# A change to a kernel

A Trainium2 kernel in raw Bass. Each change is traced through the code before it is run; then its result is given, and at the end why.

## The inputs

From the reference program:

~~~python
D_MODEL = 1024
BATCH = 1
SEQ = 512
DEPTH = 2
DEC_BATCH = 8
DEC_SEQ = 1
PAST_LEN = 256
PAGE_SIZE = 128
N_PAGES = PAST_LEN // PAGE_SIZE
HEAD_DIM = 64
W_A = D_MODEL // 2
W_B = D_MODEL - W_A
H_A = W_A // HEAD_DIM
H_B = W_B // HEAD_DIM
H_IDX = 4
D_IDX = 64
TOPK_MAX = 256
D_FF = 4 * D_MODEL
ROPE_THETA = 10000.0
EPS = 1e-6
Q_BLOCK = 128
RET_CHUNK = 128
COL_SIZES = (W_A, W_A, W_A, H_IDX * D_IDX, D_IDX, H_IDX, W_B, W_B, W_B, W_B)
N_IN = sum(COL_SIZES)
kernel_name = "hymba_dsa_retention_decoder_step"
F32 = jnp.float32
_drawn_inputs = setup_inputs
def setup_inputs(seed: int = 0) -> dict:
    key = jax.random.key(seed)
    ks = jax.random.split(key, 20)
    used = DEC_BATCH * N_PAGES
    n_pool = used + max(1, used // 4)
    nrm = jax.random.normal
    def gain(k, shape):
        return 1.0 + 0.05 * nrm(k, shape, F32)
    page_table = jax.random.permutation(ks[0], n_pool)[:used].reshape(DEC_BATCH, N_PAGES).astype(jnp.int32)
    return {
        "x_prompt": nrm(ks[1], (BATCH, SEQ, D_MODEL), F32),
        "x_sample": nrm(ks[2], (DEC_BATCH, DEC_SEQ, D_MODEL), F32),
        "cache_k": nrm(ks[3], (DEPTH, n_pool, PAGE_SIZE, H_A, HEAD_DIM), F32),
        "cache_v": nrm(ks[4], (DEPTH, n_pool, PAGE_SIZE, H_A, HEAD_DIM), F32),
        "cache_kidx": nrm(ks[5], (DEPTH, n_pool, PAGE_SIZE, D_IDX), F32),
        "state_ret": nrm(ks[6], (DEPTH, DEC_BATCH, H_B, HEAD_DIM, HEAD_DIM), F32),
        "page_table": page_table,
        "w_in": nrm(ks[7], (DEPTH, D_MODEL, N_IN), F32) * D_MODEL ** -0.5,
        "w_out": nrm(ks[8], (DEPTH, D_MODEL, D_MODEL), F32) * D_MODEL ** -0.5,
        "g_ret": gain(ks[9], (DEPTH, W_B)),
        "g_mix_pre": gain(ks[10], (DEPTH, D_MODEL)),
        "g_mix_post": gain(ks[11], (DEPTH, D_MODEL)),
        "g_ffn_pre": gain(ks[12], (DEPTH, D_MODEL)),
        "g_ffn_post": gain(ks[13], (DEPTH, D_MODEL)),
        "w_up": nrm(ks[14], (DEPTH, D_MODEL, D_FF), F32) * D_MODEL ** -0.5,
        "w_down": nrm(ks[15], (DEPTH, D_FF, D_MODEL), F32) * D_FF ** -0.5,
    }
def setup_inputs(seed=0):
    import zlib
    import numpy as np
    out = dict(_drawn_inputs(seed))
    spreads = {}
    factors = {}
    for name, (base, spread) in spreads.items():
        noise = np.random.default_rng([zlib.crc32(name.encode()), seed]).standard_normal(out[name].shape)
        drawn = base * np.exp(spread * noise) if base else spread * noise
        out[name] = __import__('jax').numpy.asarray(drawn.astype(out[name].dtype))
    for name, factor in factors.items():
        out[name] = (out[name] * factor).astype(out[name].dtype)
    return out
~~~

## The kernel

This version passes the check below. Parts that the changes do not touch are left out, as marked.

~~~python
import numpy as np
import concourse.bass as bass
from concourse import mybir
from contextlib import ExitStack
F32 = mybir.dt.float32
I32 = mybir.dt.int32
ALU = mybir.AluOpType
ACT = mybir.ActivationFunctionType
AX_X = mybir.AxisListType.X
D = 1024
DEPTH = 2
SEQ = 512
# ... lines 13 to 17 left out
HD = 64
NH = 8
NI = 4
FF = 4 * D
P = 128
# ... lines 23 to 26 left out
NT = SEQ // P
TILES = NT + 1
TOPK_P = min(256, SEQ // 4)
TOPK_S = min(256, L // 4)
W = 512
W_IDX = NI * HD + HD + NI
# ... lines 33 to 44 left out
P_SLOTS = 4
# ... lines 46 to 48 left out
MARK = -3e38
ATT_SCALE = HD ** -0.5
def rows(t):
    return P if t < NT else NB
def token_cols(t):
    return slice(t * P, t * P + rows(t))
# ... lines 55 to 136 left out
PER_LAYER = dict(
    proj_done=40, tok_mm=2, tr_mm=19, ts_mm=3, dot_mm=12, sdot_mm=1, wm_mm=1, ssc_mm=1, cache_used=16,
    vrep_mm=1, spt_mm=1, att_mm=32, pt_mm=32, pv_mm=32, as_mm=1, ra_mm=8, su_mm=4, o_mm=4, bt_mm=5, mt_done=16,
    stat_mm=6, st_mm=168, tok_std=6, proj_read=40, tr_read=19, ts_read=3, dot_read=12, srelu_done=1,
    wm_ready=1, sp_exp=2, vrep_ready=2, spt_ready=1, p_exp=32, pt_ready=32, as_read=1, blk_read=4, gate_exp=5,
    gstd_ready=5, bt_read=5, sq_ready=64, wo_read=16, std_ready=6, h_ready=32, p1_ready=24, c11_act=20, f11_ready=16,
    f22_ready=16, f21_ready=16, f12_ready=16, rtok_ready=2, rope_done=25, wx_ready=1, comb_done=12, bias_ready=3,
    ssc_read=1, sbias_ready=1, smx_ready=2, sp_ready=2, om_ready=2, att_read=32, p_ready=32, gate_ready=5,
# ... lines 145 to 164 left out
    def up(sem):
        n[sem.num] = n.get(sem.num, 0) + 1
        return n[sem.num]
    return n, up
def build(nc, x, w_idx, w_all, gains, g_first, g_ret, cache_k, cache_v, cache_ki, state, pages, tab_cos, tab_sin,
# ... lines 170 to 172 left out
    with ctx:
        def sb(name, shape, dt=F32):
            return ctx.enter_context(nc.sbuf_tensor(name, shape, dt))
        x_feat = sb("x_feat", [P, KD, TOK])
        h_feat = sb("h_feat", [P, KD, TOK])
        mix = sb("mix", [P, KD, TOK])
        wring = [sb(f"wring{i}", [P, UNIT]) for i in range(SLOTS)]
        BIG = 4 * TILES * W + 3 * 4 * SEQ
        FFT, SUM_AT, SUM_SET = (KD + FT) * TOK, BIG + 2368, 1024
        arena = sb("arena", [P, BIG + CSLOTS * 4 * L + 3 * W + 256 + 384 + 512])
        big = arena[:, 0:BIG]
        osb = big[:, 0:KD * TOK].rearrange("p (j n) -> p j n", n=TOK)
        ff = big[:, KD * TOK:(FT + KD) * TOK].rearrange("p (j n) -> p j n", n=TOK)
        TW = 2 * WIDE + SEQ // 2
        def sums_of(a, at, n):
            v = a[:, at:at + n * TW].rearrange("p (j n) -> p j n", n=TW)
            return v[:, :, 0:WIDE], v[:, :, WIDE:2 * WIDE], v[:, :, 2 * WIDE:TW]
        ft2, ft3, ft4 = sums_of(arena, FFT, FT // 2)
        at = [0]
        def part(size, **kw):
            at[0] += size
            return big[:, at[0] - size:at[0]].rearrange("p (t n) -> p t n", **kw)
        kT = part(4 * SEQ, n=SEQ)
        zr = [part(TILES * W, n=W) for _ in range(2)]
        v_tok = part(TILES * W, n=W)
        gate = part(TILES * W, n=W)
        qT = part(4 * SEQ, n=SEQ)
        kbd = part(NT * W, n=W)
        mix_flat = mix.rearrange("p j n -> p (j n)")
        ht2, ht3, ht4 = sums_of(mix_flat, 0, KD // 2)
        p1_more = sb("p1_more", [P, EARLY - P1_SLOTS, WIDE])
        p1_more_flat = p1_more.rearrange("p i n -> p (i n)")
        qiT = kbd[:, 0:2, :]
        kdup = sb("kdup", [P, NT, P])
        wi = sb("wi", [P, TILES, NI])
        causal_bias = sb("causal_bias", [P, P])
        CACHE = CSLOTS * 4 * L
        sel_bias = arena[:, BIG + CACHE + 3 * W:BIG + CACHE + 3 * W + 256 + 384 + 512]
        masks = [causal_bias[:, 0:P], sel_bias[:, 0:256], sel_bias[:, 256:640], sel_bias[:, 640:1152]]
        top8 = sb("top8", [P, 8])
        s_sbw = [sb(f"s_sb{i}", [P, TOK]) for i in range(2)]
        s_sb = [a[:, 0:W] for a in s_sbw]
        p_sbw = [sb(f"p_sb{i}", [P, TOK]) for i in range(2)]
        p_sb = [a[:, 0:W] for a in p_sbw] + [p1_more_flat[:, i * W:(i + 1) * W] for i in range(P_SLOTS - 2)]
        pt_sbw = [sb("pt_sb0", [P, TOK]), sb("pt_sb1", [P, 2 * WIDE])]
        pt_sb = [a[:, 0:W] for a in pt_sbw]
        temps = arena[:, BIG + CACHE:BIG + CACHE + 3 * W]
        sqr = [pt_sbw[1][:, i * WIDE:(i + 1) * WIDE] for i in range(2)]
        attm = temps[:, 0:NH * P].rearrange("p (h n) -> p h n", n=P)
        qTd = temps[:, NH * P:NH * P + 4 * P].rearrange("p (h n) -> p h n", n=P)
        raw = [temps[:, i * W:(i + 1) * W] for i in range(3)]
        rt = p_sb
        s_bd = sb("s_bd", [P, 4, P])
        s_tmp = s_sb[0][:, 0:4 * HD].rearrange("p (h d) -> p h d", d=HD)
        mx = sb("mx", [P, 2]); neg_mx = sb("neg_mx", [P, 2])
        rsum = sb("rsum", [P, 2]); rinv = sb("rinv", [P, 2])
        gn_mu = sb("gn_mu", [P, TILES, NH]); gn_var = sb("gn_var", [P, TILES, NH])
        ssum, std, upd = pt_sbw[0], s_sbw[0], s_sbw[1]
        rstd_post, rstd_ffn = p_sbw[0], sb("rstd_ffn", [P, TOK])
        u2s = [std[:, 0:WIDE], p_sbw[1][:, 0:WIDE]]
        u3s = [upd[:, 0:WIDE], rstd_ffn[:, 0:WIDE]]
        p1s = sb("p1s", [P, P1_SLOTS, WIDE])
        p1_flat = p1s.rearrange("p i n -> p (i n)")
        rope_tmp = osq = rstd_ffn[:, 0:W]
        std_tok = sb("std_tok", [P, TILES])
        rtok = sb("rtok", [P, 3, TILES])
        gate_flat = gate.rearrange("p t n -> p (t n)")
        kit = gate_flat[0:HD, 0:NB * L].rearrange("p (b k) -> p b k", k=L)
        qis = sb("qis", [HD, NB, 32])
        wx = sb("wx", [NB, 2, P]); wm = sb("wm", [P, 2, NB])
        rs = p1_flat[:, 0:2 * L].rearrange("p (g k) -> p g k", k=L)
        works = p1_flat[0:NB, 2 * L:3 * L]; bias_s = p1_flat[0:NB, 3 * L:4 * L]
        tops = sb("tops", [NB, 8])
        qs = sb("qs", [P, NB, P]); kTs = sb("kTs", [P, 4, NB])
        caches = arena[:, BIG:BIG + CACHE]
        cring = [caches[:, i * 4 * L:(i + 1) * 4 * L] for i in range(CSLOTS)]
        st = caches[:, 0:2048]
        ps_s = rs
        mxs = sb("mxs", [P, 2]); nms = sb("nms", [P, 2]); sms = sb("sms", [P, 2]); ris = sb("ris", [P, 2])
        vrep = gate[:, 0:2, :]
        pts = gate[:, 2, :].rearrange("p (i n) -> p i n", n=P)
        qr = sb("qr", [P, 32]); kr = sb("kr", [P, 32]); vr = sb("vr", [P, HD])
        op = sb("op", [P, HD]); op2 = caches[0:NB, 2048:3072].rearrange("p (h j e) -> p h j e", h=NH, j=2); o_s = s_sb[1][0:NB]
        gcol = sb("gcol", [P, 4, KD]); gfirst = sb("gfirst", [P, KD]); gret = sb("gret", [P, W])
        cosT = sb("cosT", [P, TILES, HD]); sinT = sb("sinT", [P, TILES, HD])
        dm = sb("dm", [P, NH, P]); kdec = sb("kdec", [P, NH]); qdec = sb("qdec", [P, 4, P])
        cdec = sb("cdec", [P, 4]); gam = sb("gam", [P, 1])
        idn = sb("idn", [P, P]); exps = sb("exps", [NB, 2, P]); sel = sb("sel", [P, 2, NB])
        dg = sb("dg", [P, NH]); ones = sb("ones", [P, P]); eps = sb("eps", [P, 1])
        pg = sb("pg", [1, NB * NPAGES], I32)
        ps = ctx.enter_context(nc.psum_tensor("ps", [P, 8, 512], F32))
        per_layer = {}
        def sem(name):
            s = ctx.enter_context(nc.semaphore(name))
            if name in PER_LAYER:
                per_layer[s.num] = PER_LAYER[name]
            return s
        const_in = sem("const_in"); tabs_in = sem("tabs_in"); zeroed = sem("zeroed"); y_out = sem("y_out")
        x_in = [sem(f"x_in{i}") for i in range(len(X_CUTS) - 1)]
        gfirst_in = sem("gfirst_in")
# ... lines 273 to 324 left out
        att_mm = sem("att_mm")
        att_read = sem("att_read")
        p_exp = sem("p_exp")
# ... lines 328 to 380 left out
        dve_step = sem("dve_step")
# ... lines 382 to 401 left out
        def past(s):
            return now[0] * per_layer.get(s.num, 0)
# ... lines 404 to 512 left out
        def _(pe):
# ... lines 514 to 596 left out
            heads = [(i * HD, (i + 1) * HD) for i in range(NI + 1)]
# ... lines 598 to 607 left out
            def beside_q(i, k):
                if (i, k) == (0, KD - 1):
# ... lines 610 to 613 left out
                    for c0, c1 in [(0, P), (P, 2 * P), (2 * P, 2 * P + HD)]:
                        transpose_group(zr[0], c0, c1)
                    transpose_sample(zr[0], heads)
                if 1 <= i <= 3 and k % 4 == 1:
                    j = 4 * (i - 1) + k // 2
                    b, h = 1 + j // NI, j % NI
# ... lines 620 to 634 left out
            def beside_k(i, k):
# ... lines 636 to 646 left out
                if (i, k) == (1, KD - 1):
                    pe.wait_ge(rope_done, past(rope_done) + 2 * TILES)
                    pe.wait_ge(dot_read, past(dot_read) + 3 * NI)
                    transpose_group(zr[1], *pairs[0])
                    transpose_group(zr[1], *pairs[1])
                    transpose_sample(zr[1], pairs)
                if (i, k) in ((2, 1), (2, 3)):
                    transpose_group(zr[1], *pairs[2 + k // 2])
            def beside_v(i, k):
                if (i, k) == (1, KD - 1):
                    pe.wait_ge(rope_done, past(rope_done) + 3 * TILES)
                    pe.wait_ge(ts_read, past(ts_read) + 2)
                    transpose_group(zr[0], *pairs[0])
                    transpose_group(zr[0], *pairs[1])
                    transpose_sample(zr[0], pairs)
                if (i, k) in ((2, 1), (2, 3)):
                    transpose_group(zr[0], *pairs[2 + k // 2])
# ... lines 664 to 679 left out
            def attend(i):
# ... lines 681 to 695 left out
                if i < NT * NH and i % 2 == 0:
# ... lines 697 to 699 left out
                    else:
                        pe.wait_ge(att_read, past(att_read) + i)
                    for e in range(2):
                        rr = slice(e * HD, (e + 1) * HD)
                        mm(ps[:, 4 + e, 0:(b + 1) * P], qT[rr, h // 2, b * P:(b + 1) * P], kT[rr, h // 2, 0:(b + 1) * P],
                           start=True, stop=True).then_inc(att_mm, 1)
                if 3 <= i < NT * NH + 3:
# ... lines 707 to 712 left out
                    for m in range(j // NH + 1):
                        last = nc.tensor.transpose(ps[:, 2 + j % 2, m * P:(m + 1) * P], p_sb[j % P_SLOTS][:, m * P:(m + 1) * P], idn[:])
# ... lines 715 to 794 left out
            def chunk_turn(t):
# ... lines 796 to 798 left out
                r = rows(t)
                for h in range(4):
                    last = nc.tensor.transpose(ps[:, 3, h * r:(h + 1) * r], zr[1][0:r, t, h * P:(h + 1) * P], idn[0:r, 0:r])
                last.then_inc(bt_mm, 1)
            def beside_vb(i, k):
                if i == 0 and k % 2:
                    if k == 1:
                        pe.wait_ge(rope_done, past(rope_done) + 5 * TILES)
                        pe.wait_ge(att_read, past(att_read) + NT * NH)
                    transpose_group(zr[1], *pairs[k // 2])
                if i == 1 and k < 4:
                    transpose_group(zr[0], *pairs[k])
# ... lines 811 to 942 left out
        def _(act):
# ... lines 944 to 948 left out
            for k in range(KD):
                act.wait_ge(x_in[cut_of(X_CUTS, k)], 16)
                nc.scalar.activation(h_feat[:, k, :], x_feat[:, k, :], ACT.Copy, scale=gfirst[:, k:k + 1]).then_inc(first_h, 1)
# ... lines 952 to 994 left out
            def next_input(h, k):
                act.wait_ge(x_ready, past(x_ready) + (2 + h) * KD + k + 1)
                nc.scalar.activation(h_feat[:, k, HALVES[h]], x_feat[:, k, HALVES[h]], ACT.Copy,
                                     scale=gcol[:, 3, k:k + 1]).then_inc(h_ready, 1)
            def next_square(h, k):
                square(5, h, k, x_feat[:, k, HALVES[h]])
            def normed(norm, h, k, n):
                act.wait_ge(x_ready, past(x_ready) + n)
                nc.scalar.activation(h_feat[:, k, HALVES[h]], x_feat[:, k, HALVES[h]], ACT.Copy,
                                     scale=gcol[:, 1, k:k + 1]).then_inc(h_ready, 1)
                square(norm, h, k, x_feat[:, k, HALVES[h]])
            def evacuate(c, i):
                t = tile_order(c)[i]
                n, r = c * TILES + i, rows(t)
# ... lines 1009 to 1015 left out
                else:
# ... lines 1017 to 1019 left out
                    dst, sc = raw[m % 3][0:r, 0:(W if c else W_IDX - NI)], (1 if c == 5 else 0)
                pieces = sample_cols(c) if t == NT else [(0, W if c else W_IDX)]
                for g, (c0, c1) in enumerate(pieces):
                    rr, end = slice(32 * g, 32 * g + r), (W if c else W_IDX - NI)
                    if c1 > end:
                        nc.scalar.activation(wi[0:r, t, :], ps[rr, proj_bank(n), end - c0:c1 - c0], ACT.Copy,
                                             scale=rtok[rr, 2, t:t + 1]).then_inc(act_step, 1)
                        act.wait_ge(act_step, up(act_step))
                        c1 = end
                    done = proj_read if g == len(pieces) - 1 else act_step
                    nc.scalar.activation(dst[:, c0:c1], ps[rr, proj_bank(n), 0:c1 - c0], ACT.Copy,
                                         scale=rtok[rr, sc, t:t + 1]).then_inc(done, 1)
                    act.wait_ge(done, up(done))
                if c == 6:
                    if t >= 3:
                        act.wait_ge(gate_ready, past(gate_ready) + t - 2)
                    elif t == 0:
                        act.wait_ge(rope_done, past(rope_done) + 5 * TILES)
                    nc.scalar.activation(raw[t % 3][0:r], gate[0:r, t, :], ACT.Exp, scale=-1.0).then_inc(gate_exp, 1)
                    act.wait_ge(gate_exp, up(gate_exp))
            def take_groups(dsts):
                for d in dsts:
                    act.wait_ge(tr_mm, counts.get(tr_read.num, 0) + 1)
                    src = ps[:, 4 + (counts.get(tr_read.num, 0) - past(tr_read)) % 2, :]
                    if d is kdup:
                        keys = src[0:HD].rearrange("p (b n) -> p b n", n=P)
                        nc.scalar.activation(kdup[0:HD], keys, ACT.Copy).then_inc(act_step, 1)
                        act.wait_ge(act_step, up(act_step))
                        nc.scalar.activation(kdup[HD:P], keys, ACT.Copy).then_inc(tr_read, 1)
                        act.wait_ge(tr_read, up(tr_read))
                    else:
                        nc.scalar.activation(d, src, ACT.Copy).then_inc(tr_read, 1)
                        act.wait_ge(tr_read, up(tr_read))
            def attend(i):
                if i >= 12 and (i - 12) % NH == 0:
                    block_out((i - 12) // NH)
                if 3 <= i < NT * NH + 3:
                    j = i - 3
                    act.wait_ge(pt_mm, past(pt_mm) + j + 1)
                    if j >= 2:
                        act.wait_ge(pv_mm, past(pv_mm) + j - 1)
                    n = (j // NH + 1) * P
                    nc.scalar.activation(pt_sb[j % 2][:, 0:n], ps[:, 2 + j % 2, 0:n], ACT.Copy).then_inc(pt_ready, 1)
                    act.wait_ge(pt_ready, up(pt_ready))
                if i < NT * NH:
                    n = (i // NH + 1) * P
                    act.wait_ge(att_read, past(att_read) + i + 1)
                    nc.scalar.activation(p_sb[i % P_SLOTS][:, 0:n], s_sb[i % 2][:, 0:n], ACT.Exp,
                                         bias=neg_mx[:, i % 2:i % 2 + 1], scale=ATT_SCALE,
                                         accum_out=rsum[:, i % 2:i % 2 + 1]).then_inc(p_exp, 1)
                    act.wait_ge(p_exp, up(p_exp))
            def block_out(b):
                act.wait_ge(pv_mm, past(pv_mm) + NH * (b + 1))
                nc.scalar.activation(mix[:, 0:4, b * P:(b + 1) * P], ps[:, 6 + b % 2, :].rearrange("p (h n) -> p h n", h=4),
                                     ACT.Copy).then_inc(blk_read, 1)
                act.wait_ge(blk_read, up(blk_read))
            def gn_root(t):
                act.wait_ge(gvar_ready, past(gvar_ready) + t + 1)
                r = rows(t)
                nc.scalar.activation(gn_var[0:r, t, :], gn_var[0:r, t, :], ACT.Sqrt, bias=eps[0:r], scale=1.0 / HD).then_inc(gstd_ready, 1)
                act.wait_ge(gstd_ready, up(gstd_ready))
            def turned(t):
                act.wait_ge(bt_mm, past(bt_mm) + t + 1)
                r = rows(t)
                nc.scalar.activation(mix[:, 4:8, token_cols(t)], ps[:, 3, 0:4 * r].rearrange("p (h n) -> p h n", h=4),
                                     ACT.Copy).then_inc(bt_read, 1)
                act.wait_ge(bt_read, up(bt_read))
            def take_item(n):
                kind, m, h, u = ITEMS[n]
                act.wait_ge(mt_done, past(mt_done) + n + 1)
                bank = ps[:, item_bank(n), 0:span(h)]
                square(2, h, m, bank)
                nc.scalar.activation(osb[:, m, HALVES[h]], bank, ACT.Copy, scale=gcol[:, 0, m:m + 1]).then_inc(wo_read, 1)
                act.wait_ge(wo_read, up(wo_read))
            def keep_p1(q):
                act.wait_ge(st_mm, past(st_mm) + product_number(q, 1))
                if q >= EARLY:
                    act.wait_ge(u3_ready, past(u3_ready) + q - P1_SLOTS + 1)
                nc.scalar.activation(p1_at(q)[:, 0:SEQ // 2], ps[:, BANKS[q]["X"], 0:SEQ // 2], ACT.Copy).then_inc(p1_ready, 1)
                act.wait_ge(p1_ready, up(p1_ready))
            def take_c11(q):
                m, h = quad(q, "11")
                act.wait_ge(st_mm, past(st_mm) + product_number(q, 2))
                src = ps[:, BANKS[q]["X"], 0:SEQ // 2]
                if STAGES[q][0] == "up":
                    f = ff[:, m, HALVES[h]]
                    nc.scalar.activation(f, src, ACT.Relu).then_inc(c11_act, 1)
                    act.wait_ge(c11_act, up(c11_act))
                    nc.scalar.activation(f, f, ACT.Square).then_inc(f11_ready, 1)
                    act.wait_ge(f11_ready, up(f11_ready))
                else:
                    nc.scalar.activation(osb[:, m, HALVES[h]], src, ACT.Copy).then_inc(c11_act, 1)
                    act.wait_ge(c11_act, up(c11_act))
            def relu_square(q, which, summed, done):
                m, h = quad(q, which)
# ... lines 1115 to 1124 left out
            for l in range(DEPTH):
# ... lines 1126 to 1136 left out
                nc.scalar.activation(qis[:, :, 0:NI], ps[0:HD, 7, 0:NI * NB].rearrange("p (h b) -> p b h", b=NB), ACT.Copy).then_inc(act_step, 1)
                act.wait_ge(act_step, up(act_step))
                nc.scalar.activation(kit[:, :, PAST], ps[0:HD, 7, NI * NB:(NI + 1) * NB], ACT.Copy).then_inc(ts_read, 1)
                act.wait_ge(ts_read, up(ts_read))
                act.dma_start(ki_out[bass.ds(l, 1)].rearrange("a (t p) n -> p (a t) n", p=P), zr[0][:, 0:NT, NI * HD:(NI + 1) * HD]).then_inc(out_ki, 16)
                act.dma_start(kis_out[bass.ds(l, 1)].rearrange("a p n -> (a p) n"), zr[0][0:NB, NT, NI * HD:(NI + 1) * HD]).then_inc(out_ki, 16)
                for j in range(3 * NI):
                    b = 1 + j // NI
# ... lines 1145 to 1147 left out
                    nc.scalar.activation(s_sb[j % 2][:, 0:(b + 1) * P], ps[:, 4 + j % 2, 0:(b + 1) * P], ACT.Relu).then_inc(dot_read, 1)
# ... lines 1149 to 1175 left out
                act.dma_start(k_out[bass.ds(l, 1)].rearrange("a (t p) n -> p (a t) n", p=P), zr[0][:, 0:NT, :]).then_inc(out_k, 16)
                act.dma_start(ks_out[bass.ds(l, 1)].rearrange("a p n -> (a p) n"), zr[0][0:NB, NT, :]).then_inc(out_k, 16)
                evacuate(3, 2)
                evacuate(3, 3)
                for g in range(2):
                    act.wait_ge(smx_ready, past(smx_ready) + g + 1)
                    nc.scalar.activation(ps_s[:, g, :], ps[:, 2 + g, 0:L], ACT.Exp, bias=nms[:, g:g + 1],
                                         scale=ATT_SCALE, accum_out=sms[:, g:g + 1]).then_inc(sp_exp, 1)
# ... lines 1184 to 1212 left out
                zq = zr[1][0:NB, NT, :].rearrange("b (r d) -> b r d", d=32)
                zk = zr[0][0:NB, NT, :].rearrange("b (r d) -> b r d", d=32)
# ... lines 1215 to 1339 left out
                    next_input(1, 3)
                    now[0] = l + 1
                    evacuate(0, 0)
                    now[0] = l
                    next_input(1, 4)
                    next_square(1, 1)
                    next_input(1, 5)
                    now[0] = l + 1
                    evacuate(0, 1)
                    now[0] = l
                    next_input(1, 6)
                    next_square(1, 2)
                    next_input(1, 7)
                    for k in range(3, KD):
                        next_square(1, k)
                    now[0] = l + 1
                    token_roots(1)
                    now[0] = l
                act.wait_ge(out_ki, past(out_ki) + 32)
                act.wait_ge(out_r, past(out_r) + 48)
        @block.vector
        def _(dve):
            v = nc.vector
            v.memset(ones[:], 1.0 / D)
            v.memset(eps[:], EPS)
            for k in range(1, KD):
                dve.wait_ge(first_sq, k + 1)
                if k >= 2:
                    dve.wait_ge(first_sum, k - 1)
                v.tensor_tensor(ssum[:], ssum[:], (pt_sbw[1][:, 0:TOK], p_sbw[1])[k % 2][:], ALU.add).then_inc(first_sum, 1)
            dve.wait_ge(first_sum, KD - 1)
            v.memset(std_tok[:], 1.0)
            v.memset(s_bd[:], 0.0)
            v.memset(qis[:], 0.0)
            v.memset(qs[:], 0.0)
            v.memset(wx[:], 0.0)
            dve.drain().then_inc(zeroed, 1)
            dve.wait_ge(zeroed, 1)
            counts, up = counter()
            def inverse(h, dst):
                dve.wait_ge(std_ready, counts.get(rstd_ready.num, 0) + 1)
# ... lines 1381 to 1386 stand in the diff
                a = raw[(j * TILES + t) % 3][0:r, 0:nh * HD].rearrange("p (h d) -> p h d", d=HD)
                zt = z[0:r, t, 0:nh * HD]
                t2 = rope_tmp[0:r, 0:nh * HD].rearrange("p (h d) -> p h d", d=HD)
                cs = cosT[0:r, t:t + 1, :].to_broadcast([r, nh, HD])
                sn = sinT[0:r, t:t + 1, :].to_broadcast([r, nh, HD])
                v.tensor_tensor(zt.rearrange("p (h d) -> p h d", d=HD), a, cs, ALU.mult).then_inc(dve_step, 1)
                dve.wait_ge(dve_step, up(dve_step))
                v.tensor_tensor(t2[:, :, 0:32], a[:, :, 32:64], sn[:, :, 0:32], ALU.mult).then_inc(dve_step, 1)
# ... lines 1395 to 1400 stand in the diff
                b, h = 1 + j // NI, j % NI
                dve.wait_ge(dot_read, past(dot_read) + j + 1)
                r = s_sb[j % 2][:, 0:(b + 1) * P]
                if h == 0:
                    v.tensor_scalar(sc[b], r, wi[:, b, 0:1], None, ALU.mult).then_inc(comb_done, 1)
                    dve.wait_ge(comb_done, up(comb_done))
                else:
                    v.scalar_tensor_tensor(sc[b], r, wi[:, b, h:h + 1], sc[b], ALU.mult, ALU.add).then_inc(comb_done, 1)
                    dve.wait_ge(comb_done, up(comb_done))
                if h == NI - 1:
                    v.tensor_tensor(sc[b][:, b * P:(b + 1) * P], sc[b][:, b * P:(b + 1) * P], causal_bias[:], ALU.add).then_inc(dve_step, 1)
                    dve.wait_ge(dve_step, up(dve_step))
            def select_top(w, t8, rounds):
                for _ in range(rounds):
                    v.max(t8, w).then_inc(dve_step, 1)
                    dve.wait_ge(dve_step, up(dve_step))
                    v.match_replace(w, t8, w, MARK).then_inc(dve_step, 1)
                    dve.wait_ge(dve_step, up(dve_step))
# ... lines 1419 to 1436 stand in the diff
                    dve.wait_ge(p_exp, past(p_exp) + j + 1)
                    v.reciprocal(rinv[:, c:c + 1], rsum[:, c:c + 1]).then_inc(dve_step, 1)
                    dve.wait_ge(dve_step, up(dve_step))
                    p = p_sb[j % P_SLOTS][:, 0:n]
                    v.tensor_scalar(p, p, rinv[:, c:c + 1], None, ALU.mult).then_inc(p_ready, 1)
                    dve.wait_ge(p_ready, up(p_ready))
            def sigmoid(t, part):
                r = rows(t)
                e = raw[t % 3][0:r]
                if part == 0:
                    dve.wait_ge(gate_exp, past(gate_exp) + t + 1)
                    v.tensor_scalar(e, e, 1.0, None, ALU.add).then_inc(dve_step, 1)
                    dve.wait_ge(dve_step, up(dve_step))
                if part < 2:
                    lo = e[:, part * W // 2:(part + 1) * W // 2]
                    v.reciprocal(lo, lo).then_inc(dve_step, 1)
                    dve.wait_ge(dve_step, up(dve_step))
                if part == 2:
                    dve.wait_ge(gain_ready, past(gain_ready) + t + 1)
                    v.tensor_tensor(gate[0:r, t, :], gate[0:r, t, :], e, ALU.mult).then_inc(gate_ready, 1)
                    dve.wait_ge(gate_ready, up(gate_ready))
            def decayed_keys(t):
                v.tensor_tensor(kbd[:, t, :].rearrange("p (h d) -> p h d", d=HD), zr[0][:, t, :].rearrange("p (h d) -> p h d", d=HD),
                                kdec[:].rearrange("p (h o) -> p h o", o=1).to_broadcast([P, NH, HD]), ALU.mult).then_inc(kbd_ready, 1)
                dve.wait_ge(kbd_ready, up(kbd_ready))
            stv = st[:].rearrange("p (d e) -> p d e", e=HD)
            def sample_state(q):
                d8 = slice(8 * q, 8 * q + 8)
                tv = rt[0][:].rearrange("p (d e) -> p d e", e=HD)
                if q == 0:
                    dve.wait_ge(bounce, past(bounce) + 64)
                    dve.wait_ge(state_in, past(state_in) + 16)
                v.tensor_tensor(tv, kr[:, d8].rearrange("p (d o) -> p d o", o=1).to_broadcast([P, 8, HD]),
                                vr[:].rearrange("p (o e) -> p o e", o=1).to_broadcast([P, 8, HD]), ALU.mult).then_inc(dve_step, 1)
                dve.wait_ge(dve_step, up(dve_step))
                sq = st[:, 512 * q:512 * (q + 1)]
                done = sret_ready if q == 3 else dve_step
                v.scalar_tensor_tensor(sq, sq, gam[:], rt[0][:], ALU.mult, ALU.add).then_inc(done, 1)
                dve.wait_ge(done, up(done))
                v.tensor_tensor(tv, stv[:, d8, :], qr[:, d8].rearrange("p (d o) -> p d o", o=1).to_broadcast([P, 8, HD]), ALU.mult).then_inc(dve_step, 1)
                dve.wait_ge(dve_step, up(dve_step))
                dst = op[:] if q == 0 else rt[1][:, 0:HD]
                v.tensor_reduce(dst, rt[0][:].rearrange("p (d e) -> p e d", e=HD), AX_X, ALU.add).then_inc(dve_step, 1)
                dve.wait_ge(dve_step, up(dve_step))
                if q:
                    done = sopart if q == 3 else dve_step
                    v.tensor_tensor(op[:], op[:], rt[1][:, 0:HD], ALU.add).then_inc(done, 1)
                    dve.wait_ge(done, up(done))
            def decay_scores(c):
                for g in range(2):
# ... lines 1487 to 1489 left out
                    v.tensor_tensor(attm[:, g:NH:2, :], ps[:, 4 + g, :].rearrange("p (h n) -> p h n", h=4),
                                    dm[:, g:NH:2, :], ALU.mult).then_inc(attm_ready, 1)
                    dve.wait_ge(attm_ready, up(attm_ready))
            def next_state(c):
# ... lines 1494 to 1496 left out
                for e in range(2):
# ... lines 1498 to 1502 left out
                    else:
                        cd = cdec[:].rearrange("p (h o) -> p h o", o=1).to_broadcast([P, 4, HD])
                        v.tensor_tensor(s_tmp[rr], s_bd[rr, :, cc], cd[rr], ALU.mult).then_inc(dve_step, 1)
                        dve.wait_ge(dve_step, up(dve_step))
                        v.tensor_tensor(s_bd[rr, :, cc], s_tmp[rr], su[rr, :, cc], ALU.add).then_inc(done, 1)
                        dve.wait_ge(done, up(done))
                if c < NT - 1:
                    v.tensor_tensor(qTd[:], qT[:, :, (c + 1) * P:(c + 2) * P], qdec[:], ALU.mult).then_inc(qtd_ready, 1)
                    dve.wait_ge(qtd_ready, up(qtd_ready))
            oc = zr[1]
            def centre(t):
                r = rows(t)
                o = ps[:, 6 + t % 2, :] if t < NT else o_s[:]
                ov = o.rearrange("p (h d) -> p h d", d=HD)
                v.tensor_reduce(gn_mu[0:r, t, :], ov, AX_X, ALU.add).then_inc(dve_step, 1)
                dve.wait_ge(dve_step, up(dve_step))
                v.tensor_scalar(gn_mu[0:r, t, :], gn_mu[0:r, t, :], 1.0 / HD, None, ALU.mult).then_inc(dve_step, 1)
# ... lines 1520 to 1523 left out
            def variance(t):
                r = rows(t)
                dve.wait_ge(osq_ready, past(osq_ready) + t + 1)
                v.tensor_reduce(gn_var[0:r, t, :], osq[0:r].rearrange("p (h d) -> p h d", d=HD), AX_X, ALU.add).then_inc(gvar_ready, 1)
                dve.wait_ge(gvar_ready, up(gvar_ready))
            def finish(t):
                r = rows(t)
                dve.wait_ge(gstd_ready, past(gstd_ready) + t + 1)
                v.reciprocal(gn_var[0:r, t, :], gn_var[0:r, t, :]).then_inc(dve_step, 1)
                dve.wait_ge(dve_step, up(dve_step))
                ocv = oc[0:r, t, :].rearrange("p (h d) -> p h d", d=HD)
                v.tensor_tensor(ocv, ocv, gn_var[0:r, t, :].rearrange("p (h o) -> p h o", o=1).to_broadcast([r, NH, HD]), ALU.mult).then_inc(dve_step, 1)
                dve.wait_ge(dve_step, up(dve_step))
                v.tensor_tensor(oc[0:r, t, :], oc[0:r, t, :], gate[0:r, t, :], ALU.mult).then_inc(b_ready, 1)
                dve.wait_ge(b_ready, up(b_ready))
            def update(g, h, k):
                hc = HALVES[h]
                if g == 0:
                    v.tensor_tensor(upd[:, hc], osb[:, k, hc], rstd_post[:, hc], ALU.mult).then_inc(dve_step, 1)
                else:
                    v.scalar_tensor_tensor(upd[:, hc], osb[:, k, hc], gcol[:, g, k:k + 1], rstd_post[:, hc], ALU.mult, ALU.mult).then_inc(dve_step, 1)
                dve.wait_ge(dve_step, up(dve_step))
                v.tensor_tensor(x_feat[:, k, hc], x_feat[:, k, hc], upd[:, hc], ALU.add).then_inc(x_ready, 1)
# ... lines 1547 to 1549 left out
            def normalise(h, k):
                dve.wait_ge(h_ready, past(h_ready) + KD * h + k + 1)
                v.tensor_tensor(h_feat[:, k, HALVES[h]], h_feat[:, k, HALVES[h]], rstd_ffn[:, HALVES[h]], ALU.mult).then_inc(hn_ready, 1)
# ... lines 1553 to 1587 left out
            def second_sum(q):
                dve.wait_ge(st_mm, past(st_mm) + product_number(q, 6))
                dve.wait_ge(p1_ready, past(p1_ready) + q + 1)
                v.tensor_tensor(u2s[q % 2], ps[:, BANKS[q]["Y"], 0:WIDE], p1_at(q), ALU.add).then_inc(u2_ready, 1)
                dve.wait_ge(u2_ready, up(u2_ready))
            def third_sum(q):
                y, p1 = ps[:, BANKS[q]["Y"], 0:WIDE], p1_at(q)
                if adds_up(q):
                    x, bank = place(q, "11"), ps[:, BANKS[q]["X"], 0:SEQ // 2]
                    dve.wait_ge(st_mm, past(st_mm) + product_number(q, 2))
                    v.tensor_tensor(x, x, bank, ALU.add).then_inc(c11_dve, 1)
# ... lines 1599 to 1602 left out
                v.tensor_tensor(u3s[q % 2], y, p1, ALU.add).then_inc(u3_ready, 1)
                dve.wait_ge(u3_ready, up(u3_ready))
                if adds_up(q):
                    for which, u in (("21", u3s[q % 2][:, 0:SEQ // 2]), ("22", u3s[q % 2]), ("12", u2s[q % 2])):
                        o = place(q, which)
                        v.tensor_tensor(o, o, u, ALU.add).then_inc(dve_step, 1)
                        dve.wait_ge(dve_step, up(dve_step))
            def take_c22(q):
                dve.wait_ge(st_mm, past(st_mm) + product_number(q, 5))
                o = place(q, "22")
                v.tensor_tensor(o, o if adds_up(q) else u3s[q % 2], ps[:, BANKS[q]["W"], 0:WIDE], ALU.add).then_inc(c22_ready, 1)
# ... lines 1614 to 1619 left out
            def take_c12(q):
                dve.wait_ge(st_mm, past(st_mm) + product_number(q, 3))
                o = place(q, "12")
                v.tensor_tensor(o, o if adds_up(q) else u2s[q % 2], ps[:, BANKS[q]["W"], 0:WIDE], ALU.add).then_inc(c12_ready, 1)
# ... lines 1624 to 1629 left out
            def token_scales(h):
                dve.wait_ge(tok_std, past(tok_std) + (6 if h else 1))
                ts = slice(2, TILES) if h else slice(0, 2)
                v.reciprocal(rtok[:, 0, ts], std_tok[:, ts]).then_inc(dve_step, 1)
                dve.wait_ge(dve_step, up(dve_step))
                v.tensor_scalar(rtok[:, 1, ts], rtok[:, 0, ts], HD ** -0.5, None, ALU.mult).then_inc(dve_step, 1)
                dve.wait_ge(dve_step, up(dve_step))
                v.tensor_scalar(rtok[:, 2, ts], rtok[:, 0, ts], NI ** -0.5 * HD ** -0.5, None, ALU.mult).then_inc(rtok_ready, 1)
                dve.wait_ge(rtok_ready, up(rtok_ready))
            sc = masks
            for l in range(DEPTH):
# ... lines 1641 to 1645 left out
                rope(0, 0)
                rope(0, 1)
                if l:
                    token_scales(1)
                for i in range(2, TILES):
                    rope(0, i)
# ... lines 1652 to 1654 left out
                v.tensor_tensor(wx[:].rearrange("b g (q h) -> b (g q) h", h=32)[:, :, 0:NI],
                                exps[:].rearrange("b g (q h) -> b (g q) h", h=32)[:, :, 0:NI],
                                wv.to_broadcast([NB, NB, NI]), ALU.mult).then_inc(wx_ready, 1)
                dve.wait_ge(wx_ready, up(wx_ready))
                rope(1, 0)
                for j in range(3 * NI):
                    combine(j)
                    if j % 4 == 3:
                        rope(1, 1 + j // 4)
                rope(1, 4)
# ... lines 1665 to 1668 left out
                rope(2, 0)
                select_top(sc[1], top8[:], TOPK_P // 8 - 6)
                block_mask(1)
                rope(2, 1)
# ... lines 1673 to 1676 left out
                v.tensor_scalar(bias_s[:], works[:], MARK, NEG, ALU.not_equal, ALU.mult).then_inc(sbias_ready, 1)
                dve.wait_ge(sbias_ready, up(sbias_ready))
                rope(2, 2)
                select_top(sc[2], top8[:], 3)
                rope(2, 3)
                select_top(sc[2], top8[:], 3)
                rope(2, 4)
                select_top(sc[2], top8[:], TOPK_P // 8 - 6)
                block_mask(2)
                select_top(sc[3], top8[:], 8)
                for g in range(2):
                    dve.wait_ge(cache_used, past(cache_used) + 4 * g + 4)
                    v.reduce_max(mxs[:, g:g + 1], ps[:, 2 + g, 0:L], AX_X).then_inc(dve_step, 1)
                    dve.wait_ge(dve_step, up(dve_step))
                    v.tensor_scalar(nms[:, g:g + 1], mxs[:, g:g + 1], -ATT_SCALE, None, ALU.mult).then_inc(smx_ready, 1)
                    dve.wait_ge(smx_ready, up(smx_ready))
                select_top(sc[3], top8[:], 2)
                for g in range(2):
                    dve.wait_ge(sp_exp, past(sp_exp) + g + 1)
                    v.reciprocal(ris[:, g:g + 1], sms[:, g:g + 1]).then_inc(dve_step, 1)
                    dve.wait_ge(dve_step, up(dve_step))
                    v.tensor_scalar(ps_s[:, g, :], ps_s[:, g, :], ris[:, g:g + 1], None, ALU.mult).then_inc(sp_ready, 1)
                    dve.wait_ge(sp_ready, up(sp_ready))
                select_top(sc[3], top8[:], TOPK_P // 8 - 10)
                block_mask(3)
                dve.wait_ge(tr_mm, past(tr_mm) + 7)
                rope(4, 0)
                rope(4, 1)
                for g in range(2):
                    dve.wait_ge(cache_used, past(cache_used) + NB + 4 * g + 4)
                    dve.wait_ge(vrep_ready, past(vrep_ready) + g + 1)
                    v.scalar_tensor_tensor(vrep[:, g, :], vrep[:, g, :], ps_s[:, g, PAST:L], ps[:, 2 + g, :],
                                           ALU.mult, ALU.add).then_inc(dve_step, 1)
                    dve.wait_ge(dve_step, up(dve_step))
                    vg = vrep[:, g, :].rearrange("p (h d) -> p h d", d=HD)
                    v.tensor_tensor(vg, vg, dg[:].rearrange("p (h o) -> p h o", o=1).to_broadcast([P, NH, HD]), ALU.mult).then_inc(om_ready, 1)
                    dve.wait_ge(om_ready, up(om_ready))
                for n in range(ATT_FROM, 7 * TILES):
                    c, i = divmod(n, TILES)
                    if (c, i) == (5, 1):
                        dve.wait_ge(out_k, past(out_k) + 32)
                        dve.wait_ge(tr_mm, past(tr_mm) + 11)
                        dve.wait_ge(ts_mm, past(ts_mm) + 3)
                    steps = head_steps(c, i)
# ... lines 1721 to 1727 stand in the diff
                        for part in range(len(steps), 3):
                            sigmoid(i - 1, part)
                        decayed_keys(i - 1)
                sigmoid(TILES - 1, 0)
                sigmoid(TILES - 1, 1)
                sigmoid(TILES - 1, 2)
                decay_scores(0)
                sample_state(0)
                sample_state(1)
                for c in range(NT):
                    next_state(c)
                    centre(c)
                    if c < NT - 1:
                        decay_scores(c + 1)
                    variance(c)
                    if c < 2:
                        sample_state(c + 2)
                    if c == 3:
                        dve.wait_ge(bounce_o, past(bounce_o) + 16)
                        v.tensor_tensor(o_s[:].rearrange("b (h e) -> b h e", e=HD), op2[:, :, 0, :], op2[:, :, 1, :], ALU.add).then_inc(dve_step, 1)
                        dve.wait_ge(dve_step, up(dve_step))
                        centre(NT)
                    finish(c)
                variance(NT)
                finish(NT)
                dve.wait_ge(gains_in, past(gains_in) + 32)
                inverse(0, rstd_post)
                for k in range(KD):
                    update(0, 0, k)
                inverse(0, rstd_ffn)
                for k in range(KD):
                    normalise(0, k)
                inverse(1, rstd_post)
                for k in range(KD):
                    update(0, 1, k)
                inverse(1, rstd_ffn)
                for k in (4, 5, 6, 7, 0, 1, 2, 3):
                    normalise(1, k)
                for j in range(4):
                    hidden_sums(j)
                for j in range(4):
                    hidden_last(j)
# ... lines 1770 to 1818 left out
                for k in range(KD if l == DEPTH - 1 else 0):
                    o = osb[:, k, HALVES[1]]
                    v.scalar_tensor_tensor(o, o, gcol[:, 2, k:k + 1], rstd_post[:, HALVES[1]], ALU.mult, ALU.mult).then_inc(last_upd, 1)
# ... lines 1822 to 1828 left out
        def _(pool):
            pool.wait_ge(zeroed, 1)
            counts, up = counter()
            def centred_squares(t):
                r = rows(t)
# ... lines 1834 to 1836 left out
                nc.gpsimd.tensor_tensor(osq[0:r], zr[1][0:r, t, :], zr[1][0:r, t, :], ALU.mult).then_inc(osq_ready, 1)
                pool.wait_ge(osq_ready, up(osq_ready))
            def add_square(norm, h, k):
# ... lines 1840 to 1842 left out
                if not square_first(norm, h, k):
                    hc = HALVES[h]
                    added = square_number(now[0], norm, h, k)[1]
                    nc.gpsimd.tensor_tensor(ssum[:, hc], ssum[:, hc], sqr[added % 2][:, 0:span(h)], ALU.add).then_inc(sq_used, 1)
                    pool.wait_ge(sq_used, up(sq_used))
            def sum_pair(q, n):
# ... lines 1849 to 1858 left out
                dst, in0, in1, op = {1: (s1, a21, a22, ALU.add), 2: (s2, s1, a11, ALU.subtract),
# ... lines 1860 to 1868 left out
            for l in range(DEPTH):
# ... lines 1870 to 1878 left out
                for t in range(TILES):
                    r = rows(t)
                    pool.wait_ge(gate_exp, past(gate_exp) + t + 1)
                    nc.gpsimd.tensor_tensor(gate[0:r, t, :], gate[0:r, t, :], gret[0:r, :], ALU.mult).then_inc(gain_ready, 1)
# ... lines 1883 to 2002 left out
~~~

## The check

Each version is built for the chip and then run in the instruction-level simulator with its race detector on. The run must end, and the outputs must be finite and agree with the reference within bounds. A version can fail by a data race, a semaphore race, a deadlock, NaN or inf, wrong values, a read of memory that it has not written, or a refusal by the build. The simulator fills memory that was never written with NaN and refuses most reads of bytes that still belong to an earlier tile. The race detector takes semaphore waits and drains, with what follows from them, as order. Queue order serves between TensorE's matmuls and transposes, except in the row-tile case below; on another engine it does not order a compute instruction's write after an earlier compute instruction's read, whatever the distance. It also counts as data races, when nothing orders them, two engines on one PSUM bank and 32-partition quadrant, reads included; two matmuls from different row tiles of one tiling mode into one bank and quadrant; and two Pool instructions in which different Q7 cores both read or both write the same 16 partitions, the cores being counted from each operand's start partition. A wait on an engine's compute instruction covers its earlier compute instructions. Most reads of SBUF or PSUM bytes last written under another tensor's name are refused, padding included.

## Change 1, to the kernel above

~~~diff
--- before.py
+++ after.py
@@ -1381,6 +1381,9 @@
                 v.reciprocal(dst[:, HALVES[h]], std[:, HALVES[h]]).then_inc(rstd_ready, 1)
                 dve.wait_ge(rstd_ready, up(rstd_ready))
             def rope(c, i):
+                rope_products(c, i)
+                rope_sum(c, i)
+            def rope_products(c, i):
                 j, nh = {0: 0, 1: 1, 2: 2, 4: 3, 5: 4}[c], (NH if c else NI + 1)
                 z, t, r = zr[j % 2], i, rows(i)
                 dve.wait_ge(proj_read, past(proj_read) + c * TILES + t + 1)
@@ -1395,6 +1398,10 @@
                 dve.wait_ge(dve_step, up(dve_step))
                 v.tensor_tensor(t2[:, :, 32:64], a[:, :, 0:32], sn[:, :, 32:64], ALU.mult).then_inc(dve_step, 1)
                 dve.wait_ge(dve_step, up(dve_step))
+            def rope_sum(c, i):
+                j, nh = {0: 0, 1: 1, 2: 2, 4: 3, 5: 4}[c], (NH if c else NI + 1)
+                r = rows(i)
+                zt = zr[j % 2][0:r, i, 0:nh * HD]
                 v.tensor_tensor(zt, zt, rope_tmp[0:r, 0:nh * HD], ALU.add).then_inc(rope_done, 1)
                 dve.wait_ge(rope_done, up(rope_done))
             def combine(j):
@@ -1419,18 +1426,21 @@
             def block_mask(b):
                 v.tensor_scalar(sc[b], sc[b], MARK, NEG, ALU.not_equal, ALU.mult).then_inc(bias_ready, 1)
                 dve.wait_ge(bias_ready, up(bias_ready))
+            def masked_max(i):
+                b, c = i // NH, i % 2
+                n = (b + 1) * P
+                dve.wait_ge(att_mm, past(att_mm) + i + 1)
+                if i >= 2:
+                    dve.wait_ge(p_exp, past(p_exp) + i - 1)
+                v.tensor_tensor_reduce(out=s_sb[c][:, 0:n], in0=ps[:, 4 + c, 0:n], in1=masks[b],
+                                       scale=1.0, scalar=-3e38, op0=ALU.add, op1=ALU.max, accum_out=mx[:, c:c + 1]).then_inc(dve_step, 1)
+                dve.wait_ge(dve_step, up(dve_step))
+                v.tensor_scalar(neg_mx[:, c:c + 1], mx[:, c:c + 1], -ATT_SCALE, None, ALU.mult).then_inc(att_read, 1)
+                dve.wait_ge(att_read, up(att_read))
             def attend(i):
-                if i < NT * NH:
-                    b, c = i // NH, i % 2
-                    n = (b + 1) * P
-                    dve.wait_ge(att_mm, past(att_mm) + i + 1)
-                    if i >= 2:
-                        dve.wait_ge(p_exp, past(p_exp) + i - 1)
-                    v.tensor_tensor_reduce(out=s_sb[c][:, 0:n], in0=ps[:, 4 + c, 0:n], in1=masks[b],
-                                           scale=1.0, scalar=-3e38, op0=ALU.add, op1=ALU.max, accum_out=mx[:, c:c + 1]).then_inc(dve_step, 1)
-                    dve.wait_ge(dve_step, up(dve_step))
-                    v.tensor_scalar(neg_mx[:, c:c + 1], mx[:, c:c + 1], -ATT_SCALE, None, ALU.mult).then_inc(att_read, 1)
-                    dve.wait_ge(att_read, up(att_read))
+                if i < NT * NH and i % 2 == 0:
+                    masked_max(i)
+                    masked_max(i + 1)
                 if 1 <= i <= NT * NH:
                     j = i - 1
                     n, c = (j // NH + 1) * P, j % 2
@@ -1721,7 +1731,9 @@
                     for s, (slot, step) in enumerate(steps):
                         attend(step)
                         if s == 0 and n <= 6 * TILES:
-                            rope((n - 1) // TILES, (n - 1) % TILES)
+                            rope_products((n - 1) // TILES, (n - 1) % TILES)
+                        if s == min(1, len(steps) - 1) and n <= 6 * TILES:
+                            rope_sum((n - 1) // TILES, (n - 1) % TILES)
                         if n > 6 * TILES and s < 3:
                             sigmoid(i - 1, s)
                     if n > 6 * TILES:
~~~

### Trace

1. The hunks, all on the VectorE queue.
- Hunk 1: `rope` becomes `rope_products` then `rope_sum`. Touches `raw`, `zr`, `rope_tmp`, `proj_read`, `dve_step`.
- Hunk 2: `rope_sum` recomputes `zt` and holds the add into `zr` with `rope_done`.
- Hunk 3: `masked_max(i)` is split out of `attend`, and an even step runs it for `i` and `i + 1`. Touches banks 4 and 5, `masks`, `s_sb`, `mx`, `neg_mx`, `att_mm`, `p_exp`, `dve_step`, `att_read`.
- Hunk 4: in the attention loop `rope_products` runs at `s == 0` and `rope_sum` at `s == min(1, len(steps) - 1)`.

2. Hunks 1 and 2. `zt = zr[j % 2][0:r, i, 0:nh * HD]` equals the old `z[0:r, t, 0:nh * HD]` with `t = i`. A direct `rope(c, i)` emits the same four instructions and waits. No new operand appears.

3. Counts of hunk 3. `NT * NH` is 32. Even `i` from 0 to 30 give pairs (0, 1) to (30, 31), so `att_read` still gains 32 per layer, matching `att_read=32`. `NH` is even, so both members of a pair share `b` and `n`.

4. VectorE order in the first steps, values relative to the layer.
- `attend(0)`: max(0) waits `att_mm` 1; max(1) waits `att_mm` 2; `att_read` reaches 2.
- `attend(1)`: j = 0 waits `p_exp` 1, reads `rsum[:, 0]`, scales `p_sb[0]`.
- `attend(2)`: max(2) waits `att_mm` 3 and `p_exp` 1, `att_read` 3. max(3) waits `att_mm` 4 and `p_exp` 2, `att_read` 4. Then j = 1 waits `p_exp` 2 and issues `v.reciprocal(rinv[:, 1:2], rsum[:, 1:2])`.
- `attend(3)`: j = 2 waits `p_exp` 3 and reads `rsum[:, 0]`.

In the old order the reciprocal of j = 1 stood in `attend(2)`, ahead of max(3) in `attend(3)`. It now follows max(3).

5. What guarded the reuse of `rsum`? ScalarE writes it in the Exp with `accum_out=rsum[:, i % 2:i % 2 + 1]`. The only waits printed in its `attend(i)` ahead of that Exp are `att_read >= i + 1`, for `i >= 3` `pt_mm >= j + 1` with `j = i - 3` (and `pv_mm`), and the `block_out` wait at `i` = 12, 20, 28.
Old code, Exp(3): it waited for `att_read` 4, raised by max(3), which came after the reciprocal of j = 1 and its `dve_step` wait. That wait ordered the overwrite of column 1 after its read.
New code: `att_read` 4 is raised before that reciprocal is issued, so this guard is gone.

6. Does `pt_mm` restore the order? Exp(3) follows `act.wait_ge(pt_mm, 1)`, the transposes of `p_sb[0]` in TensorE's step 3 (j = 0). The wait ahead of those transposes is in lines 707 to 712, left out. The data transposed is `p_sb[j % P_SLOTS]` for j = 0, produced at `p_ready` 1 in VectorE's `attend(1)`. The reciprocal of j = 1 is covered only by `p_ready` 2 or a later VectorE increment.
Earlier on the TensorE queue the printed wait is step 2's `pe.wait_ge(att_read, 2)`, raised in `attend(0)`. No printed wait reaches past max(3).
So ScalarE's Exp(3) writes `rsum[:, 1]` while VectorE's reciprocal of j = 1 reads the same 128 × 4 bytes, with no printed order between them. The Trainium skill page "Trainium Architecture — The Big Picture" states that engines run in parallel and synchronise only through semaphores. This is a write-after-read race between two engines.

7. Middle and last trips. For i = 16, VectorE runs max(16), max(17) with `att_read` 18, then the reciprocal of j = 15 on column 1. Exp(17) waits for `att_read` 18 and `pt_mm` 15 (j = 14), which follows the scaling of step 14, not 15. The same gap opens. For i = 30 it is Exp(31) against j = 29. The `block_out` waits fall on even steps and name `pv_mm` 8, 16, 24, which are older work. The race recurs at every odd step from 3 to 31, in both layers.
Column 0: Exp(i) for even i waits for `att_read` i + 1 from max(i), which follows the reciprocal of j = i − 2 in `attend(i - 1)` and its `dve_step` wait. That column stays ordered.

8. Can the pairing deadlock first? max(i + 1) needs `att_mm >= i + 2`. TensorE issues both matmuls in `for e in range(2)` at the even step i after `att_read >= i`, which the pair of step i − 2 supplies. max(i + 1) also needs `p_exp >= i`, from Exp(i − 1), which waits for `att_read` i and `pt_mm` i − 3. Both come from VectorE work of steps up to i − 2. VectorE already waited for `p_exp >= i` later in the same `attend(i)`, so that wait moves only slightly earlier. The printed waits form no cycle.

9. `s_sb`, `neg_mx`, banks, `p_sb`.
- max(i + 1) overwrites `s_sb[1]` and `neg_mx[:, 1]`, last read by Exp(i − 1); `dve.wait_ge(p_exp, past(p_exp) + i - 1)` evaluated at i + 1 closes it.
- `mx` is read behind `dve_step` and rewritten after the `att_read` wait.
- TensorE rewrites banks 4 and 5 at step i + 2 behind `att_read >= i + 2`, which covers both reads.
- Exp(i) writes `p_sb[i % 4]`, last read by the transposes of j = i − 4, which `pt_mm >= i - 2` covers.
- `rinv` is used only on VectorE, each use behind a `dve_step` or `p_ready` wait.

10. Hunk 4. Between products and sum stands one `attend(step)`. `sigmoid` runs only for `n > 30` and rope only for `n <= 30`, so they never share a trip. `rope_tmp` is `rstd_ffn[:, 0:W]`, which `attend` does not touch, so the products survive until the sum. `rope_done` still counts 25.
The increment comes one attention step later. Whether another engine waits for `rope_done` ahead of the work that step needs depends on `head_steps` and on lines 1009 to 1019, which are left out. With one step in a trip, both conditions hold at `s == 0` and the order is unchanged. An empty `steps` runs neither call, as before.

11. Weighing. The operands and instructions are those of the old code with the same shapes, so the build should accept them. The printed waits show no deadlock; the delayed `rope_done` of step 10 cannot be settled from the printed lines. The fault the printed lines do show is that of steps 5 to 7: `rsum[:, 1]` is overwritten by Exp(3) with no semaphore after VectorE's reciprocal of j = 1. The gap is one of ordering, so it holds on every schedule, and it is met in the first attention block of layer 0, ahead of any wrong value it might cause. The forecast is a data race on `rsum`.

Verdict before the run: it fails with a data race (chance of passing: 7 in 100).

### Result

The version failed with a data race.

~~~text
RaceCondition: Single-core race (core 0)
WRITE(rsum) without proper synchronization with prior op READ(rsum) which is DVE instruction #252, but this WRITE is only synchronized with DVE instructions through #251.
Prior Instruction I-9775 : DVE Reciprocal wait:S[p_exp]>=2 out=[dt.float32@rinv_set+1:[[2, 128], [1, 1]]] in=[dt.float32@rsum_set+1:[[2, 128], [1, 1]]]  update:S[dve_step]++1
Current Instruction I-6730 : ACT Activation wait:S[att_read]>=4 out=[dt.float32@p1_more_set+512:[[1056, 128], [1, 128]], dt.float32@rsum_set+1:[[2, 128], [1, 1]]] in=[dt.float32@s_sb1_set:[[520, 128], [1, 128]], dt.float32@neg_mx_set+1:[[2, 128], [1, 1]], 0.125, 0] func=ActivationFunctionType.Exp  update:S[p_exp]++1
~~~

## Trying a fix

Steps 5 to 7 found this fault. The WRITE(rsum) with `wait:S[att_read]>=4` is Exp(3); the unordered READ is DVE instruction #252, the reciprocal of j = 1 behind `p_exp` 2, while ScalarE is ordered only through #251. Exp(i) needs a wait for `p_ready` i − 1.

~~~diff
--- before.py
+++ after.py
@@ -1065,4 +1065,6 @@
                     n = (i // NH + 1) * P
                     act.wait_ge(att_read, past(att_read) + i + 1)
+                    if i >= 2:
+                        act.wait_ge(p_ready, past(p_ready) + i - 1)
                     nc.scalar.activation(p_sb[i % P_SLOTS][:, 0:n], s_sb[i % 2][:, 0:n], ACT.Exp,
                                          bias=neg_mx[:, i % 2:i % 2 + 1], scale=ATT_SCALE,
~~~

`p_ready` i − 1 is raised by the scaling of j = i − 2, which follows the reciprocal that reads the reused column. That work lies in VectorE's `attend(i - 1)` and needs only Exp(i − 2), so no cycle arises and the paired maxima stay. No count or space changes. The remaining risk is the delayed `rope_done`, whose waits in left-out lines and whose place beside `evacuate(6, 0)` the first race may have hidden. Chance of passing: 87 in 100.

The patched version passed the check.

The run confirms that this wait orders the reuse of `rsum`; the patched version was not run on a chip. It cures the fault and keeps the pairs, but gives up the overlap of an odd Exp(i) with the scaling of j = i − 2. For even i `att_read` already covered that work. "needs only Exp(i − 2)" is false: for odd i it also stands behind `masked_max(i)` and `att_mm` i + 1. The split of `rope` was not tested alone.

## Why change 1 failed

The rule, from the message and from the Trainium skill page "Trainium Architecture — The Big Picture": engines are ordered only by semaphores, so an overwrite needs a wait that covers the earlier read. Before the change the wait for `att_read` i + 1 gave that order, because `attend(i)` raised it after the previous step's reciprocal. A chip is exposed too: should the Exp land first, step 1 is normalised by step 3's row sums. How often that happens was not run.

The trace in hindsight. Steps 4 to 6 decided it. Step 5's "The only waits printed" is false: `act.wait_ge(pt_ready, up(pt_ready))` and the `blk_read` wait also precede the Exp; both name ScalarE's own increments and do not cover the read. Step 6's "covered only by `p_ready` 2 or a later VectorE increment" is false too: the reciprocal's own `dve_step` increment covers it, though in the printed lines only VectorE waits for `dve_step`. Step 6 rested on left-out TensorE waits; the message settles that none covers the reciprocal. Step 7's recurrence at odd steps 5 to 31 was not shown by a run. Step 10's doubt about the delayed `rope_done` rested on left-out lines; the patched version keeps that split and ends in the simulator without deadlock.

To carry over. When a change moves a semaphore increment earlier in an engine's queue, list the reads it now passes and check each buffer the waiting engine overwrites, small `accum_out` columns included. A two-slot buffer whose reuse leaned on that increment loses that guard where the increment now passes the buffer's read, and races unless another wait covers the read.
